# A change to a kernel

A Trainium2 kernel in Tile for eight cores. Each change is traced through the code before it is run; then its result is given, and at the end why.

## The inputs

From the reference program:

~~~python
D_MODEL = 1024
BATCH = 1
SEQ = 256
DEPTH = 1
N_MIXERS = 3
N_LAYERS_A = len(range(0, DEPTH, N_MIXERS))
N_LAYERS_B = len(range(1, DEPTH, N_MIXERS))
N_LAYERS_C = len(range(2, DEPTH, N_MIXERS))
DEEPNORM_ALPHA = (2.0 * DEPTH) ** 0.25
DEEPNORM_BETA = (8.0 * DEPTH) ** -0.25
LN_EPS = 1e-5
A_HEADS = 8
A_HEAD_DIM = D_MODEL // A_HEADS
MOBA_BLOCK = 256
MOBA_TOPK = 3
MOBA_Q_CHUNK = 16
REL_BUCKETS = 32
REL_MAX_DIST = 128
B_GROUPS = 8
B_WIDTH = 2 * D_MODEL
B_CHUNK = 128
C_HEADS = 4
C_KEY_DIM = D_MODEL // 2
C_VAL_DIM = D_MODEL
C_DK = C_KEY_DIM // C_HEADS
C_DV = C_VAL_DIM // C_HEADS
C_GATE_RANK = 16
C_GATE_NORMALIZER = 16.0
C_CHUNK = 64
C_IN_WIDTH = 2 * C_KEY_DIM + 2 * C_VAL_DIM + C_GATE_RANK
N_EXPERTS = 32
TOP_K = 4
D_EXPERT = D_MODEL
SWIGLU_LIMIT = 7.0
SWIGLU_ALPHA = 1.702
MOE_ROW_BLOCK = 128
kernel_name = "hybrid_moba_gmlp_gla_moe_deepnorm"
_drawn_inputs = setup_float32
def setup_float32(seed: int = 0) -> dict:
    key = jax.random.key(0)
    ks = jax.random.split(key, 23)
    f32 = jnp.float32
    D = D_MODEL
    def nrm(k, shape, scale):
        return jax.random.normal(k, shape, f32) * scale
    return {
        "x": nrm(ks[0], (BATCH, SEQ, D), 1.0),
        "rel_bias": nrm(ks[1], (REL_BUCKETS, A_HEADS), 0.5),
        "a_w_in": nrm(ks[2], (N_LAYERS_A, D, 3 * D), D ** -0.5),
        "a_w_out": nrm(ks[3], (N_LAYERS_A, D, D), D ** -0.5 * DEEPNORM_BETA),
        "b_w_in": nrm(ks[4], (N_LAYERS_B, D, 2 * B_WIDTH), D ** -0.5),
        "b_ln_g": 1.0 + nrm(ks[5], (N_LAYERS_B, B_WIDTH), 0.02),
        "b_ln_b": nrm(ks[6], (N_LAYERS_B, B_WIDTH), 0.02),
        "b_w_s": nrm(ks[7], (N_LAYERS_B, B_GROUPS, B_CHUNK, B_CHUNK), B_CHUNK ** -0.5),
        "b_b_s": 1.0 + nrm(ks[8], (N_LAYERS_B, B_GROUPS, B_CHUNK), 0.02),
        "b_w_out": nrm(ks[9], (N_LAYERS_B, B_WIDTH, D), B_WIDTH ** -0.5 * DEEPNORM_BETA),
        "c_w_in": nrm(ks[10], (N_LAYERS_C, D, C_IN_WIDTH), D ** -0.5),
        "c_w_gk_up": nrm(ks[11], (N_LAYERS_C, C_GATE_RANK, C_KEY_DIM), C_GATE_RANK ** -0.5),
        "c_b_gk": nrm(ks[12], (N_LAYERS_C, C_KEY_DIM), 0.1),
        "c_norm_g": 1.0 + nrm(ks[13], (N_LAYERS_C, C_DV), 0.02),
        "c_w_out": nrm(ks[14], (N_LAYERS_C, C_VAL_DIM, D), C_VAL_DIM ** -0.5 * DEEPNORM_BETA),
        "ln_g": 1.0 + nrm(ks[15], (DEPTH, 2, D), 0.02),
        "ln_b": nrm(ks[16], (DEPTH, 2, D), 0.02),
        "moe_w_router": nrm(ks[17], (DEPTH, D, N_EXPERTS), D ** -0.5),
        "moe_b_router": nrm(ks[18], (DEPTH, N_EXPERTS), 0.01),
        "moe_w_gate_up": nrm(ks[19], (DEPTH, N_EXPERTS, D, 2 * D_EXPERT), D ** -0.5),
        "moe_b_gate_up": nrm(ks[20], (DEPTH, N_EXPERTS, 2 * D_EXPERT), 0.01),
        "moe_w_down": nrm(ks[21], (DEPTH, N_EXPERTS, D_EXPERT, D), D_EXPERT ** -0.5 * DEEPNORM_BETA),
        "moe_b_down": nrm(ks[22], (DEPTH, N_EXPERTS, D), 0.01),
    }
def setup_float32(seed=0):
    import zlib
    import numpy as np
    out = dict(_drawn_inputs(seed))
    spreads = {}
    factors = {'moe_b_router': 3.173, 'moe_b_gate_up': 8.0, 'moe_b_down': 8.0}
    for name, (base, spread) in spreads.items():
        noise = np.random.default_rng([zlib.crc32(name.encode()), seed]).standard_normal(out[name].shape)
        drawn = base * np.exp(spread * noise) if base else spread * noise
        out[name] = __import__('jax').numpy.asarray(drawn.astype(out[name].dtype))
    for name, factor in factors.items():
        out[name] = (out[name] * factor).astype(out[name].dtype)
    return out
def setup_inputs():
    return {k: jnp.asarray(v).astype(jnp.bfloat16) for k, v in setup_float32(0).items()}
~~~

## The kernel

This version passes the check below.

~~~python
import math
import numpy as np
import concourse.bass as bass
import concourse.tile as tile
from concourse import mybir
F32 = mybir.dt.float32
BF = mybir.dt.bfloat16
ALU = mybir.AluOpType
ACTF = mybir.ActivationFunctionType
AX = mybir.AxisListType
ALL8 = ("core_a", "core_b", "hbm")
ALPHA = 2.0 ** 0.25
EPS = 1e-5
C = 64
NE = 4
NBUF = 13
def input_shard_spec():
    return {
        "rel_bias": (None, ALL8),
        "a_w_in": (None, "hbm", None),
        "a_w_out": (None, ALL8, None),
        "moe_w_gate_up": (None, ALL8, None, None),
        "moe_b_gate_up": (None, ALL8, None),
        "moe_w_down": (None, ALL8, None, None),
        "moe_b_down": (None, ALL8, None),
    }
def _bucket(n):
    if n < 16:
        return max(n, 0)
    v = np.float32(np.log(np.float32(n) / np.float32(16))) / np.float32(math.log(8.0)) * np.float32(16)
    return min(16 + int(v), 31)
def _onehot():
    oh = np.zeros((33, 384), np.float32)
    for u in range(383):
        n = 255 - u
        if n >= 0:
            oh[_bucket(n), u] = 1
        else:
            oh[32, u] = -1e30
    return oh
def kernel(tc, ins, outs):
    nc = tc.nc
    import ml_dtypes
    from contextlib import ExitStack
    from concourse.libnrt import PhysicalAddress, get_dma_mask_from_physical, logical_to_physical_core_id
    out = outs[0]
    ohdram = nc.inline_tensor(_onehot().astype(ml_dtypes.bfloat16), name="kohot")
    V, A, T, G, SP = nc.vector, nc.scalar, nc.tensor, nc.gpsimd, nc.sync
    es = ExitStack()
    with es:
        es.enter_context(tc.manual_schedule())
        const = es.enter_context(tc.sbuf_pool(name="const", bufs=1))
        shr = es.enter_context(tc.sbuf_pool(name="shr", bufs=1))
        small = es.enter_context(tc.sbuf_pool(name="small", bufs=1))
        wpool = es.enter_context(tc.sbuf_pool(name="wp", bufs=NBUF))
        gqs = const.tile([128, 128], F32, name="gqs")
        sel = const.tile([128, 2, 32], BF, name="sel")
        iota_t = const.tile([128, 256], BF, name="iota")
        qsel = const.tile([4, 128], BF, name="qsel")
        fold = const.tile([128, 48], F32, name="fold")
        ident_t = const.tile([128, 128], BF, name="ident")
        flip_t = const.tile([128, 128], BF, name="flip")
        upper_t = const.tile([128, 128], BF, name="upper")
        ones_t = const.tile([128, 128], BF, name="ones")
        eps2 = const.tile([128, 2], F32, name="eps2")
        mh = const.tile([128, 1], F32, name="mh")
        scr = const.tile([128, 1], F32, name="scr")
        r1 = shr.tile([128, 2, 1024], BF, name="r1")
        HX = 1088
        hx = shr.tile([128, 2, HX], BF, name="hx")
        r3 = [shr.tile([128, 2, 256], BF, name=f"r3{q}") for q in range(4)]
        og = shr.tile([128, 8, 256], BF, name="og")
        rqk = shr.tile([128, 2, 256], BF, name="rqk")
        rv = shr.tile([128, 2, 128], BF, name="rv")
        cc = es.enter_context(tc.collective(
            replica_groups=[list(range(8))],
            shared_outs=[r1[:], hx[:], og[:], rqk[:], rv[:]] + [r[:] for r in r3], sems=9))
        s1, s2, s4, s5, s6 = cc.sems[:5]
        s3 = cc.sems[5:]
        pa = ExitStack()
        att = pa.enter_context(tc.sbuf_pool(name="att", bufs=1))
        rb = small.tile([33, 1], BF, name="rb")
        oh = att.tile([33, 384], BF, name="oh")
        wout = att.tile([128, 1024], BF, name="wout")
        wr = small.tile([128, 4, 2, 32], BF, name="wr")
        V.memset(ones_t[:], 1.0)
        V.memset(rb[32:33, :], 1.0)
        SP.dma_start(out=wout[:], in_=ins["a_w_out"][0])
        A.dma_start(out=rb[0:32, :], in_=ins["rel_bias"][:, :])
        A.dma_start(out=oh[:], in_=ohdram[:, :])
        G.affine_select(ident_t[:], ones_t[:], pattern=[[1, 128]], compare_op=ALU.is_equal, fill=0.0, base=0,
                        channel_multiplier=-1)
        G.affine_select(flip_t[:], ones_t[:], pattern=[[1, 128]], compare_op=ALU.is_equal, fill=0.0, base=-127,
                        channel_multiplier=1)
        G.affine_select(upper_t[:], ones_t[:], pattern=[[1, 128]], compare_op=ALU.is_gt, fill=0.0, base=0,
                        channel_multiplier=-1)
        ident = ident_t[:]
        V.memset(eps2[:, 0:1], 0.0)
        V.memset(eps2[:, 1:2], EPS)
        V.memset(mh[:], -0.5)
        bd = small.tile([8, 4, 2, 256], BF, name="bd")
        V.memset(bd[:], 0.0)
        V.tensor_reduce(fold[:, 0:32], ident.rearrange("p (a b) -> p b a", b=32), AX.X, ALU.add)
        V.tensor_scalar(gqs[:].rearrange("p (a b) -> p a b", b=32),
                        fold[:, 0:32].unsqueeze(1).to_broadcast([128, 4, 32]), 1.0 / 1024, None, ALU.mult)
        V.tensor_reduce(fold[:, 32:48], ident.rearrange("p (a b) -> p b a", b=16), AX.X, ALU.add)
        V.memset(sel[:], 0.0)
        for j in range(2):
            V.tensor_copy(sel[:, j, j::2], fold[:, 32:48])
        V.tensor_copy(qsel[:].rearrange("q (a b) -> q a b", b=32),
                      ident[0:4, 0:4].unsqueeze(2).to_broadcast([4, 4, 32]))
        A.dma_start(out=wr[:], in_=ins["moe_w_router"][0].rearrange("(q p h) e -> p q h e", q=4, h=2))
        pid = nc.partition_id()
        own, oth = bass.ds(pid % 2, 1), bass.ds(1 - pid % 2, 1)
        x_sb = att.tile([128, 2, 512], BF, name="x_sb")
        xv = ins["x"][0].rearrange("(j p) c -> p j c", p=128)
        SP.dma_start(out=x_sb[:], in_=xv[:, :, bass.ds(pid % 2 * 512, 512)])
        wqkv = att.tile([128, 4, 3, 256], BF, name="wqkv")
        win = ins["a_w_in"][0].rearrange("(k p) f -> p k f", p=128)
        for i in range(3):
            SP.dma_start(out=wqkv[:, :, i, :], in_=win[:, :, bass.ds(pid // 2 * 256 + i * 1024, 256)])
        xo = small.tile([128, 256], BF, name="xo")
        for q in range(4):
            G.dma_start(out=xo[32 * q:32 * q + 32, :],
                        in_=ins["x"][0][bass.ds(pid * 32, 32), q * 256:(q + 1) * 256])
        lnq = att.tile([4, 4, 256], BF, name="lnq")
        br = small.tile([1, 32], BF, name="br")
        bgr = small.tile([64, 128], BF, name="bgr")
        toep = att.tile([128, 256], BF, name="toep")
        tape = att.tile([1, 384], BF, name="tape")
        engs = [mybir.EngineType.PE, mybir.EngineType.DVE, mybir.EngineType.Activation, mybir.EngineType.Pool]
        def peers(arm):
            chip0 = arm.logical - arm.logical % 8
            return [logical_to_physical_core_id(chip0 + r, arm.node_id_4, trn_type="TRN2") for r in range(8)]
        wgu, wdn = {}, {}
        flight = []
        def paced(dst, src):
            d = SP.dma_start(out=dst, in_=src)
            if len(flight) >= 4:
                tc.add_manual_dep(
                    d.ins, flight[-4].ins.name,
                    mybir.DependencyInfo(mybir.DependencyClass.Sync, mybir.DependencyReason.DATA),
                    reason="bounded number of weight loads in flight")
            flight.append(d)
        def load_gu(e):
            src = ins["moe_w_gate_up"][0][e].rearrange("(k p) f -> p k f", p=128)
            for hf in range(2):
                for h in range(2):
                    t = wpool.tile([128, 8, 512], BF, name="wt")
                    f0 = h * 1024 + hf * 512
                    for k in range(0, 8, 2):
                        paced(t[:, k:k + 2, :], src[:, k:k + 2, f0:f0 + 512])
                    wgu[e, hf, h] = t
        def load_dn(e):
            src = ins["moe_w_down"][0][e].rearrange("(k p) f -> p k f", p=128)
            for hf in range(2):
                t = wpool.tile([128, 8, 512], BF, name="wt")
                if (e, hf) != (NE - 1, 1):
                    for k in range(0, 8, 2):
                        paced(t[:, k:k + 2, :], src[:, k:k + 2, hf * 512:hf * 512 + 512])
                    for a in range(2):
                        wdn[e, 2 * hf + a] = t[:, :, a * 256:a * 256 + 256]
                else:
                    for a in range(2):
                        c0 = hf * 512 + a * 256
                        for k0, k1 in ((0, 4), (4, 8)) if a == 0 else ((0, 4), (4, 6), (6, 8)):
                            paced(t[:, k0:k1, a * 256:a * 256 + 256], src[:, k0:k1, c0:c0 + 256])
                        wdn[e, 2 * hf + a] = t[:, :, a * 256:a * 256 + 256]
        def load_all():
            load_gu(0)
            for e in range(1, NE):
                load_gu(e)
                load_dn(e - 1)
            load_dn(NE - 1)
        load_all()
        lngb = small.tile([128, 4, 256], F32, name="lngb")
        bgu = small.tile([128, NE, 2, 8], F32, name="bgu")
        h1 = small.tile([128, 256], F32, name="h1")
        z = small.tile([128, 256], F32, name="z")
        zz = small.tile([128, 256], F32, name="zz")
        def residual(n, src):
            w = small.tile([128, 256], F32, name="rw" + n)
            r = small.tile([128, 2, 256], BF, name="rr" + n)
            V.tensor_scalar(w[:], src, ALPHA, None, ALU.mult)
            V.tensor_copy(r[:, 0, :], w[:])
            V.tensor_tensor(r[:, 1, :], w[:], r[:, 0, :], ALU.subtract)
            return r
        def layer_norm(ps, n, gi, psum, tag, dst):
            st = small.tile([128, 2], F32, name="st" + n)
            A.activation(z[:], ps, ACTF.Square, accum_out=st[:, 1:2])
            V.tensor_reduce(st[:, 0:1], ps, AX.X, ALU.add)
            pst = psum.tile([128, 2], F32, name="pst" + n, tag=tag)
            T.matmul(pst[:], gqs[:], st[:], start=True, stop=True)
            mt = small.tile([128, 4], F32, name="mt" + n)
            V.tensor_tensor(mt[:, 0:2], pst[:], eps2[:], ALU.add)
            V.scalar_tensor_tensor(mt[:, 2:3], mt[:, 0:1], mt[:, 0:1], mt[:, 1:2], ALU.mult, ALU.subtract,
                                   reverse1=True)
            G.tensor_tensor(mt[:, 3:4], mt[:, 2:3], mh[:], ALU.pow)
            V.scalar_tensor_tensor(zz[:], ps, mt[:, 0:1], lngb[:, gi, :], ALU.subtract, ALU.mult)
            V.scalar_tensor_tensor(dst, zz[:], mt[:, 3:4], lngb[:, 2 + gi, :], ALU.mult, ALU.add)
        with tc.psum_pool(name="psA", bufs=1) as psA:
            A.activation(scr[:], mh[:], ACTF.Exp)
            wm = psA.tile([128, 128], F32, name="wm", tag="b0")
            def warm(n):
                for _ in range(n):
                    T.matmul(wm[:], ones_t[:], ones_t[:], start=True, stop=True)
            warm(26)
            tp_ps = psA.tile([1, 384], F32, name="tp_ps", tag="b7")
            T.matmul(tp_ps[:], rb[:], oh[:], start=True, stop=True)
            V.tensor_copy(tape[:], tp_ps[:])
            tsrc = tape[:]
            A.dma_start(out=toep[:], in_=bass.AP(tsrc.tensor, tsrc.offset, [list(tsrc.ap[0]), [1, 128], [1, 256]]))
            warm(10)
            xT = att.tile([128, 4, 2, 128], BF, name="xT")
            for j in range(2):
                ps = psA.tile([128, 4, 128], BF, name="xt_ps", tag=f"b{1 + j}")
                for k in range(4):
                    T.transpose(ps[:, k, :], x_sb[:, j, k * 128:(k + 1) * 128], ident)
                (V.tensor_copy if j == 0 else A.copy)(xT[:, :, j, :], ps[:])
            warm(10)
            xTf = xT[:].rearrange("p k j t -> p k (j t)")
            qT_ps = psA.tile([128, 2, 256], F32, name="qT_ps", tag="b3")
            kT_ps = psA.tile([128, 2, 256], F32, name="kT_ps", tag="b4")
            v_ps = psA.tile([128, 2, 2, 128], F32, name="v_ps", tag="b5")
            for i, ps in enumerate((qT_ps, kT_ps)):
                for hd in range(2):
                    for k in range(4):
                        T.matmul(ps[:, hd, :], wqkv[:, k, i, hd * 128:hd * 128 + 128], xTf[:, k, :],
                                 start=k == 0, stop=k == 3)
            for j in range(2):
                for k in range(4):
                    T.matmul(v_ps[:, j].rearrange("p h d -> p (h d)"), xT[:, k, j, :], wqkv[:, k, 2, :],
                             start=k == 0, stop=k == 3)
            scale = 128.0 ** -0.5
            sqk = att.tile([128, 2, 256], BF, name="sqk")
            sv = att.tile([128, 2, 128], BF, name="sv")
            V.tensor_scalar(sqk[:, 0:1, :], qT_ps[:, oth, :], scale, None, ALU.mult)
            A.copy(sqk[:, 1:2, :], kT_ps[:, oth, :])
            A.copy(sv[:].unsqueeze(2), v_ps[:, :, oth, :])
            for arm in tc.SwitchCoreId([mybir.EngineType.Pool]):
                phys = peers(arm)
                rank = arm.logical % 8
                dst = PhysicalAddress.from_phys(phys[rank ^ 1], node_id=arm.node_id_4)
                mask = get_dma_mask_from_physical(phys[rank], phys[rank ^ 1])
                cc.remote_dma(rqk[:], sqk[:], remote_sem=s5, pid=dst.pnc, routing_id=dst.rid, dma_engine_mask=mask)
                cc.remote_dma(rv[:], sv[:], remote_sem=s6, pid=dst.pnc, routing_id=dst.rid, dma_engine_mask=mask)
            inc = bin(mask).count("1")
            G.dma_start(out=lnq[:, 0:2, :], in_=ins["ln_g"][0].rearrange("l (q c) -> q l c", q=4))
            G.dma_start(out=lnq[:, 2:4, :], in_=ins["ln_b"][0].rearrange("l (q c) -> q l c", q=4))
            G.dma_start(out=bgr[:], in_=ins["moe_b_gate_up"][0].rearrange("e (m f) -> (e m) f", f=128))
            G.dma_start(out=br[:], in_=ins["moe_b_router"][:, :])
            for j in range(2):
                G.dma_start(out=bd[4 * j:4 * j + 4, :, j, :],
                            in_=ins["moe_b_down"][0].rearrange("e (q c) -> e q c", q=4))
            warm(24)
            qT = att.tile([128, 256], BF, name="qT")
            kT = att.tile([128, 256], BF, name="kT")
            v = att.tile([128, 2, 128], BF, name="v")
            cc.wait_inc(s5, inc, acquire=[rqk[:]])
            V.scalar_tensor_tensor(qT[:].unsqueeze(1), qT_ps[:, own, :], scale, rqk[:, 0:1, :], ALU.mult, ALU.add)
            V.tensor_tensor(kT[:].unsqueeze(1), kT_ps[:, own, :], rqk[:, 1:2, :], ALU.add)
            s_pss = []
            for j in range(2):
                n = 128 * (j + 1)
                s_ps = psA.tile([128, n], F32, name="s_ps", tag=f"b{6 + j}")
                T.matmul(s_ps[:], qT[:, j * 128:(j + 1) * 128], kT[:, 0:n], start=True, stop=False)
                T.matmul(s_ps[:], flip_t[:], toep[:, 256 - n:256], start=False, stop=True)
                s_pss.append(s_ps)
            warm(12)
            p_sb = [att.tile([128, 128 * (j + 1)], BF, name=f"p{j}") for j in range(2)]
            nm = [small.tile([128, 1], F32, name=f"nm{j}") for j in range(2)]
            sm = [small.tile([128, 1], F32, name=f"sm{j}") for j in range(2)]
            for j in range(2):
                V.tensor_reduce(nm[j][:], s_pss[j][:], AX.X, ALU.max, negate=True)
                A.activation(p_sb[j][:], s_pss[j][:], ACTF.Exp, bias=nm[j][:], scale=1.0, accum_out=sm[j][:])
            cc.wait_inc(s6, inc, acquire=[rv[:]])
            for j in range(2):
                V.reciprocal(sm[j][:], sm[j][:])
                V.tensor_scalar(p_sb[j][:], p_sb[j][:], sm[j][:], None, ALU.mult)
            V.tensor_tensor(v[:].unsqueeze(2), v_ps[:, :, own, :], rv[:].unsqueeze(2), ALU.add)
            pT_ps = psA.tile([128, 3, 128], BF, name="pT_ps", tag="b0")
            T.transpose(pT_ps[:, 0, :], p_sb[0][:], ident)
            T.transpose(pT_ps[:, 1, :], p_sb[1][:, 0:128], ident)
            T.transpose(pT_ps[:, 2, :], p_sb[1][:, 128:256], ident)
            pT = att.tile([128, 3, 128], BF, name="pT")
            V.tensor_copy(pT[:], pT_ps[:])
            o_ps = psA.tile([128, 256], F32, name="o_ps", tag="b3")
            T.matmul(o_ps[:, 0:128], v[:, 0, :], pT[:, 0, :], start=True, stop=True)
            T.matmul(o_ps[:, 128:256], v[:, 0, :], pT[:, 1, :], start=True, stop=False)
            T.matmul(o_ps[:, 128:256], v[:, 1, :], pT[:, 2, :], start=False, stop=True)
            oT = att.tile([128, 256], BF, name="oT")
            V.tensor_copy(oT[:], o_ps[:])
            tpart = att.tile([128, 2, 1024], BF, name="tpart")
            oTv = oT[:].rearrange("d (p j) -> d j p", j=2)
            for j in range(2):
                for h in range(2):
                    ps = psA.tile([128, 512], F32, name="t_ps", tag=f"b{[1, 2, 4, 5][2 * j + h]}")
                    T.matmul(ps[:], oTv[:, j, :], wout[:, h * 512:(h + 1) * 512], start=True, stop=True)
                    (V.tensor_copy if h == 0 else A.copy)(tpart[:, j, h * 512:(h + 1) * 512], ps[:])
            G.iota(iota_t[:], pattern=[[1, 256]], base=1, channel_multiplier=0, allow_small_or_imprecise_dtypes=True)
            V.memset(og[:], 0.0)
            i1 = cc.remote_dma_broadcast_einops(r1[:], tpart[:], remote_sem=s1,
                                                rearrange="R (S p) j c -> S (R p) j c")
            for hf in range(2):
                ps = psA.tile([128, 512], F32, name="ln_ps", tag=f"b{6 + hf}")
                T.matmul(ps[:], qsel[:], lnq[:, 2 * hf:2 * hf + 2, :].rearrange("q a c -> q (a c)"),
                         start=True, stop=True)
                V.tensor_copy(lngb[:, 2 * hf:2 * hf + 2, :].rearrange("q a c -> q (a c)"), ps[:])
            ps = psA.tile([128, NE, 2, 8], BF, name="bg_ps", tag="b3")
            T.transpose(ps[:].rearrange("p e h m -> p (e h m)"), bgr[:], ident[0:64, 0:64])
            V.tensor_copy(bgu[:], ps[:])
            V.tensor_scalar(bgu[:, :, 1, :], bgu[:, :, 1, :], 1.0, None, ALU.add)
            rx = residual("1", xo[:])
            z_ps = psA.tile([128, 256], F32, name="z_ps", tag="b6")
            for s in range(2):
                T.matmul(z_ps[:], ident, rx[:, s, :], start=s == 0, stop=False)
            cc.wait_inc(s1, i1, acquire=[r1[:]])
            for q in range(4):
                for j in range(2):
                    T.matmul(z_ps[32 * q:32 * q + 32, :], sel[:, j, :], r1[:, j, q * 256:(q + 1) * 256],
                             start=False, stop=j == 1)
            layer_norm(z_ps[:], "1", 0, psA, "b7", h1[:])
            hl = att.tile([128, 2, 256], BF, name="hl")
            V.tensor_copy(hl[:, 0, :], h1[:])
            V.tensor_tensor(hl[:, 1, :], h1[:], hl[:, 0, :], ALU.subtract)
            hT_ps = psA.tile([128, 2, 2, 128], BF, name="hT_ps", tag="b3")
            for s in range(2):
                for hh in range(2):
                    T.transpose(hT_ps[:, s, hh, :], hl[:, s, hh::2], ident)
            hT = att.tile([128, 2, 2, 128], BF, name="hT")
            V.tensor_copy(hT[:], hT_ps[:])
            hs = att.tile([32, HX], BF, name="hs")
            for hf in range(2):
                ps = psA.tile([32, 2, 256], F32, name="hs_ps", tag=f"b{1 + hf}")
                for q in range(2):
                    qq = hf * 2 + q
                    T.matmul(ps[:, q, :], ident[:, 32 * qq:32 * qq + 32], hl[:, 0, :], start=True, stop=True)
                A.copy(hs[:, hf * 512:(hf + 1) * 512], ps[:].rearrange("p a c -> p (a c)"))
            lg_ps = psA.tile([32, 32], F32, name="lg_ps", tag="b4")
            T.matmul(lg_ps[:], ones_t[0:1, 0:32], br[:], start=True, stop=False)
            for s in range(2):
                for q in range(4):
                    for hh in range(2):
                        T.matmul(lg_ps[:], hT[:, s, hh, 32 * q:32 * q + 32], wr[:, q, hh, :],
                                 start=False, stop=s + q + hh == 5)
            lg = small.tile([32, 32], F32, name="lg")
            V.tensor_copy(lg[:], lg_ps[:])
            m8 = small.tile([32, 8], F32, name="m8")
            V.max(m8[:], lg[:])
            nm = small.tile([32, 1], F32, name="rnm")
            V.tensor_scalar(nm[:], m8[:, 0:1], -1.0, None, ALU.mult)
            ex = small.tile([32, 32], F32, name="ex")
            A.activation(ex[:], lg[:], ACTF.Exp, bias=nm[:], scale=1.0)
            gt = small.tile([32, 32], F32, name="gt")
            sm = small.tile([32, 1], F32, name="rsm")
            V.scalar_tensor_tensor(gt[:], lg[:], m8[:, 3:4], ex[:], ALU.is_ge, ALU.mult, accum_out=sm[:])
            V.reciprocal(sm[:], sm[:])
            V.tensor_scalar(gt[:], gt[:], sm[:], None, ALU.mult)
            V.tensor_copy(hs[:, 1024:1056], gt[:])
            V.tensor_tensor(hs[:, 1056:1088], gt[:], hs[:, 1024:1056], ALU.subtract)
            i2 = cc.remote_dma_broadcast_einops(hx[:], hs[:], remote_sem=s2,
                                                repeat="R (p j) c -> S (R p) j c", sizes={"p": 16, "j": 2})
            A.activation(scr[0:32, :], mh[0:32, :], ACTF.Sigmoid)
            rh = residual("2", h1[:])
            cc.wait_inc(s2, i2, acquire=[hx[:]])
        pa.close()
        with tc.sbuf_pool(name="moe", bufs=1) as moe, tc.psum_pool(name="psB", bufs=1) as psB:
            gl = moe.tile([128, 2, 4], F32, name="gl")
            g4 = bass.ds(pid * 4 + 1024, 4)
            V.tensor_tensor(gl[:], hx[:, :, bass.ds(pid * 4 + 1024, 4)], hx[:, :, bass.ds(pid * 4 + 1056, 4)], ALU.add)
            mk = moe.tile([128, 2, 4], BF, name="mk")
            V.tensor_scalar(mk[:], gl[:], 0.0, None, ALU.is_gt)
            glb = moe.tile([128, 2, 4], BF, name="glb")
            V.tensor_copy(glb[:], gl[:])
            pc_ps = psB.tile([128, 4, 4], F32, name="pc_ps", tag="y0")
            pos_ps = pc_ps[:, 0:2, :]
            cnt_ps = pc_ps[0:1, 2:4, :]
            T.matmul(pos_ps.rearrange("p j e -> p (j e)"), upper_t[:], mk[:].rearrange("p j e -> p (j e)"),
                     start=True, stop=False)
            T.matmul(pos_ps[:, 1, :], ones_t[:], mk[:, 0, :], start=False, stop=True)
            T.matmul(cnt_ps.rearrange("p j e -> p (j e)"), ones_t[:, 0:1], mk[:].rearrange("p j e -> p (j e)"),
                     start=True, stop=True)
            gtt_ps = psB.tile([8, 128], BF, name="gtt_ps", tag="y1")
            T.transpose(gtt_ps[:], glb[:].rearrange("p j e -> p (j e)"), ident)
            gT = moe.tile([8, 128], BF, name="gT")
            A.copy(gT[:], gtt_ps[:])
            f_ps = {}
            for q in range(4):
                f_ps[q] = psB.tile([128, 2, 256], F32, name="f_ps", tag=f"f{q}")
                T.matmul(f_ps[q][:].rearrange("p j c -> p (j c)"), gT[:],
                         bd[:, q, :, :].rearrange("e j c -> e (j c)"), start=True, stop=False)
            posm = moe.tile([128, 2, 4], F32, name="posm")
            V.scalar_tensor_tensor(posm[:], pos_ps, 1.0, mk[:], ALU.add, ALU.mult)
            S = moe.tile([128, 2, 4, C], BF, name="S")
            SG = moe.tile([128, 2, 4, C], BF, name="SG")
            iob = iota_t[:, 0:C].unsqueeze(1).to_broadcast([128, 8, C])
            Sv = S[:].rearrange("p j e s -> p (j e) s")
            SGv = SG[:].rearrange("p j e s -> p (j e) s")
            V.tensor_tensor(Sv, iob, posm[:].rearrange("p j e -> p (j e)").unsqueeze(2).to_broadcast([128, 8, C]),
                            ALU.is_equal)
            G.tensor_tensor(SGv, Sv, gl[:].rearrange("p j e -> p (j e)").unsqueeze(2).to_broadcast([128, 8, C]),
                            ALU.mult)
            cnt = moe.tile([1, 8], F32, name="cnt")
            V.tensor_copy(cnt[:, 4:8], cnt_ps[:, 0, :])
            V.tensor_tensor(cnt[:, 0:4], cnt_ps[:, 1, :], cnt[:, 4:8], ALU.add)
            V.tensor_reduce(cnt[:, 4:5], cnt[:, 0:4], AX.X, ALU.max)
            cnti = moe.tile([1, 5], mybir.dt.int32, name="cnti")
            V.tensor_copy(cnti[:], cnt[:, 0:5])
            xg = moe.tile([128, 8, NE, C], BF, name="xg")
            for kk in range(4):
                ps = psB.tile([128, 2, NE * C], F32, name="xg_ps", tag=["hg", "hu", "y0", "y1"][kk])
                for a in range(2):
                    k = kk * 2 + a
                    for j in range(2):
                        T.matmul(ps[:, a, :], hx[:, j, k * 128:(k + 1) * 128],
                                 S[:, j, :, :].rearrange("p e s -> p (e s)"), start=j == 0, stop=j == 1)
                (V.tensor_copy if kk % 2 == 0 else A.copy)(
                    xg[:, 2 * kk:2 * kk + 2, :, :].rearrange("p a e s -> p a (e s)"), ps[:])
            aTs = {}
            def act(e, hf, ps):
                ms = slice(4 * hf, 4 * hf + 4)
                g = moe.tile([128, 4, C], F32, name="g", bufs=2)
                u = moe.tile([128, 4, C], F32, name="u", bufs=2)
                sg = moe.tile([128, 4, C], F32, name="sg", bufs=2)
                V.tensor_tensor(g[:], ps[:, 0], bgu[:, e, 0, ms].unsqueeze(2).to_broadcast([128, 4, C]), ALU.add)
                V.tensor_tensor(u[:], ps[:, 1], bgu[:, e, 1, ms].unsqueeze(2).to_broadcast([128, 4, C]), ALU.add)
                V.tensor_scalar(g[:], g[:], 7.0, None, ALU.min)
                A.activation(sg[:], g[:], ACTF.Sigmoid, scale=1.702)
                V.tensor_scalar(u[:], u[:], 8.0, -6.0, ALU.min, ALU.max)
                V.tensor_tensor(u[:], u[:], g[:], ALU.mult)
                V.tensor_tensor(aTs[e][:, ms, :], u[:], sg[:], ALU.mult)
            def gate_up(e, only=None):
                if only in (None, 0):
                    aTs[e] = moe.tile([128, 8, C], BF, name="aT", bufs=3)
                for hf in range(2) if only is None else [only]:
                    ps = psB.tile([128, 2, 4, C], F32, name="hps", tag=["hg", "hu"][hf])
                    for h in range(2):
                        for m in range(4):
                            for k in range(8):
                                T.matmul(ps[:, h, m, :], wgu[e, hf, h][:, k, m * 128:(m + 1) * 128],
                                         xg[:, k, e, :], start=k == 0, stop=k == 7)
                    act(e, hf, ps)
            def down(e, yps, r0, q, ks=8):
                for k in range(ks):
                    T.matmul(yps[q // 2][r0:r0 + C, (q % 2) * 256:(q % 2) * 256 + 256], aTs[e][:, k, :],
                             wdn[e, q][:, k, :], start=k == 0, stop=k == ks - 1)
            def evac(yps, q):
                ysb = moe.tile([128, 256], BF, name="ysb", bufs=4)
                A.copy(ysb[:], yps[q // 2][:, (q % 2) * 256:(q % 2) * 256 + 256])
                return ysb
            def combine(q, ysb, pr, stop=False):
                for j in range(2):
                    T.matmul(f_ps[q][:, j, :], GT[:, pr, j, :], ysb[:], start=False, stop=stop and j == 1)
            gate_up(0)
            gt_ps = psB.tile([128, 2, 2, 128], BF, name="gt_ps", tag="y0")
            for pr in range(2):
                for j in range(2):
                    T.transpose(gt_ps[:, pr, j, :], SG[:, j, 2 * pr:2 * pr + 2, :].rearrange("p e s -> p (e s)"),
                                ident)
            GT = moe.tile([128, 2, 2, 128], BF, name="GT")
            A.copy(GT[:].rearrange("p a j t -> p (a j t)"), gt_ps[:].rearrange("p a j t -> p (a j t)"))
            gate_up(1)
            yps = [psB.tile([128, 512], F32, name="yps", tag=f"y{h}") for h in range(2)]
            for q in range(4):
                down(0, yps, 0, q)
            most = nc.values_load(cnti[0:1, 4:5], engines=engs, min_val=0, max_val=256)
            with tc.If(most > C, preferred_fallthrough_block=False, label="ovf"):
                cnts = [nc.values_load(cnti[0:1, e:e + 1], engines=engs, min_val=0, max_val=256) for e in range(NE)]
                with tc.sbuf_pool(name="ovf", bufs=1) as ov:
                    for e in range(NE):
                        with tc.If(cnts[e] > C):
                            overflow(nc, ov, psB, ins, e, dict(
                                posm=posm, gl=gl, iota=iota_t[:], ident=ident, hx=hx, bgu=bgu, f_ps=f_ps))
            gate_up(2)
            for q in range(4):
                down(1, yps, C, q)
            ys = [evac(yps, q) for q in range(4)]
            gate_up(3, 0)
            for q in range(4):
                combine(q, ys[q], 0)
            gate_up(3, 1)
            yps = [psB.tile([128, 512], F32, name="yps", tag=f"y{h}") for h in range(2)]
            down(2, yps, 0, 0)
            down(2, yps, 0, 1)
            KD = 2
            at_ps = psB.tile([128, KD, 128], BF, name="at_ps", tag="hg")
            for i in range(KD):
                T.transpose(at_ps[C:128, i, :], aTs[3][:, 8 - KD + i, :], ident)
            at = moe.tile([128, KD, 128], BF, name="at")
            A.copy(at[C:128], at_ps[C:128])
            down(2, yps, 0, 2)
            ag_ps = psB.tile([128, KD, 256], F32, name="ag_ps", tag="hu")
            for i in range(KD):
                T.matmul(ag_ps[:, i, :], at[C:128, i, :], GT[C:128, 1].rearrange("p j t -> p (j t)"),
                         start=True, stop=True)
            ag = moe.tile([128, KD, 256], BF, name="ag")
            V.tensor_copy(ag[:], ag_ps[:])
            down(2, yps, 0, 3)
            z2_ps = psB.tile([128, 256], F32, name="z2_ps", tag="hg")
            for s in range(2):
                T.matmul(z2_ps[:], ident, rh[:, s, :], start=s == 0, stop=False)
            incs = []
            def send(q):
                fq = moe.tile([128, 2, 256], BF, name=f"fq{q}")
                V.tensor_copy(fq[:, 0, :], f_ps[q][:, 0, :])
                A.copy(fq[:, 1, :], f_ps[q][:, 1, :])
                incs.append(cc.remote_dma_broadcast_einops(
                    r3[q][:], fq[:], remote_sem=s3[q], rearrange="R (S p) j c -> S (R p) j c"))
            down(3, yps, C, 0)
            y0 = evac(yps, 0)
            down(3, yps, C, 1)
            y1 = evac(yps, 1)
            combine(0, y0, 1, stop=True)
            send(0)
            down(3, yps, C, 2)
            y2 = evac(yps, 2)
            combine(1, y1, 1, stop=True)
            send(1)
            down(3, yps, C, 3, ks=8 - KD)
            y3 = evac(yps, 3)
            combine(2, y2, 1, stop=True)
            send(2)
            combine(3, y3, 1)
            for i in range(KD):
                for j in range(2):
                    T.matmul(f_ps[3][:, j, :], ag[:, i, j * 128:j * 128 + 128], wdn[3, 3][:, 8 - KD + i, :],
                             start=False, stop=i == KD - 1 and j == 1)
            send(3)
            for q in range(4):
                cc.wait_inc(s3[q], incs[q], acquire=[r3[q][:]])
                for j in range(2):
                    T.matmul(z2_ps[32 * q:32 * q + 32, :], sel[:, j, :], r3[q][:, j, :], start=False,
                             stop=j == 1)
            ob = moe.tile([128, 256], BF, name="ob")
            layer_norm(z2_ps[:], "2", 1, psB, "y1", ob[:])
            for arm in tc.SwitchCoreId([mybir.EngineType.Pool]):
                phys = peers(arm)
                dst = PhysicalAddress.from_phys(phys[0], node_id=arm.node_id_4)
                masks = [get_dma_mask_from_physical(p, phys[0]) for p in phys]
                rank = arm.logical % 8
                cc.remote_dma(og[:, rank, :], ob[:], remote_sem=s4, pid=dst.pnc, routing_id=dst.rid,
                              dma_engine_mask=masks[rank])
                if rank == 0:
                    cc.wait_inc(s4, sum(bin(m).count("1") for m in masks), acquire=[og[:]])
            ov = out[0].rearrange("(r i) (q c) -> q i r c", i=32, q=4)
            for q in range(4):
                [SP, A][q % 2].dma_start(out=ov[q], in_=og[32 * q:32 * q + 32, :, :])
def overflow(nc, ov, psB, ins, e, t):
    V, A, T, G = nc.vector, nc.scalar, nc.tensor, nc.gpsimd
    N = 256 - C
    posm, gl, ident, hx, bgu, f_ps = (t[k] for k in ("posm", "gl", "ident", "hx", "bgu", "f_ps"))
    chunks = [(0, 128), (128, N - 128)]
    S = ov.tile([128, 2, N], BF, name="oS")
    SG = ov.tile([128, 2, N], BF, name="oSG")
    for j in range(2):
        V.tensor_scalar(S[:, j, :], t["iota"][:, C:256], posm[:, j, e:e + 1], None, ALU.is_equal)
        V.tensor_scalar(SG[:, j, :], S[:, j, :], gl[:, j, e:e + 1], None, ALU.mult)
    GT = ov.tile([128, 2, 2, 128], BF, name="oGT")
    gps = psB.tile([128, 2, 2, 128], BF, name="ogps", tag="hg")
    for ci, (c0, n) in enumerate(chunks):
        for j in range(2):
            T.transpose(gps[0:n, ci, j, :], SG[:, j, c0:c0 + n], ident)
        V.tensor_copy(GT[0:n, ci], gps[0:n, ci])
    xg = ov.tile([128, 8, N], BF, name="oxg")
    for k in range(8):
        ps = psB.tile([128, N], F32, name="oxps", tag=["hg", "hu"][k % 2])
        for j in range(2):
            T.matmul(ps[:], hx[:, j, k * 128:(k + 1) * 128], S[:, j, :], start=j == 0, stop=j == 1)
        V.tensor_copy(xg[:, k, :], ps[:])
    aT = ov.tile([128, 8, N], BF, name="oaT")
    wsrc = ins["moe_w_gate_up"][0][e].rearrange("(k p) f -> p k f", p=128)
    for i in range(4):
        w = ov.tile([128, 2, 8, 256], BF, name="owt")
        for h in range(2):
            G.dma_start(out=w[:, h], in_=wsrc[:, :, h * 1024 + i * 256:h * 1024 + i * 256 + 256])
        for m in range(2):
            mm = 2 * i + m
            pss = [psB.tile([128, N], F32, name="ohps", tag=tg) for tg in ("hg", "hu")]
            for h in range(2):
                for k in range(8):
                    T.matmul(pss[h][:], w[:, h, k, m * 128:(m + 1) * 128], xg[:, k, :], start=k == 0, stop=k == 7)
            g = ov.tile([128, N], F32, name="og_")
            u = ov.tile([128, N], F32, name="ou_")
            sg = ov.tile([128, N], F32, name="osg")
            V.tensor_scalar(g[:], pss[0][:], bgu[:, e, 0, mm:mm + 1], 7.0, ALU.add, ALU.min)
            V.tensor_scalar(u[:], pss[1][:], bgu[:, e, 1, mm:mm + 1], 8.0, ALU.add, ALU.min)
            V.tensor_scalar(u[:], u[:], -6.0, None, ALU.max)
            A.activation(sg[:], g[:], ACTF.Sigmoid, scale=1.702)
            V.tensor_tensor(u[:], u[:], g[:], ALU.mult)
            V.tensor_tensor(aT[:, mm, :], u[:], sg[:], ALU.mult)
    dsrc = ins["moe_w_down"][0][e].rearrange("(k p) f -> p k f", p=128)
    for q in range(4):
        w = ov.tile([128, 2, 8, 256], BF, name="owt")
        G.dma_start(out=w[:, 0], in_=dsrc[:, :, q * 256:q * 256 + 256])
        ys = ov.tile([128, 2, 256], BF, name="oys")
        for ci, (c0, n) in enumerate(chunks):
            yps = psB.tile([128, 256], F32, name="oyps", tag=["hg", "hu"][ci])
            for k in range(8):
                T.matmul(yps[0:n, :], aT[:, k, c0:c0 + n], w[:, 0, k, :], start=k == 0, stop=k == 7)
            V.tensor_copy(ys[0:n, ci, :], yps[0:n, :])
        for j in range(2):
            for ci, (c0, n) in enumerate(chunks):
                T.matmul(f_ps[q][:, j, :], GT[0:n, ci, j, :], ys[0:n, ci, :], start=False, stop=False)
~~~

## The check

Each version is built for the chip and then run in the instruction-level simulator with its race detector on. The run must end, and the outputs must be finite and agree with the reference within bounds. A version can fail by a data race, a semaphore race, a deadlock, NaN or inf, wrong values, a read of memory that it has not written, or a refusal by the build. The simulator fills memory that was never written with NaN and refuses most reads of bytes that still belong to an earlier tile. Tile gives a tile its slot at its first write; tiles of one tag take their slots in the order in which the code first writes them, while other ready work may be reordered; a deadlock over slots is found when the kernel is built.

## Change 1, to the kernel above

~~~diff
--- before.py
+++ after.py
@@ -86,6 +86,9 @@
         V.memset(ones_t[:], 1.0)
         V.memset(rb[32:33, :], 1.0)
         SP.dma_start(out=wout[:], in_=ins["a_w_out"][0])
+        w00 = wpool.tile([128, 8, 512], BF, name="wt")
+        SP.dma_start(out=w00[:, 0:2, :],
+                     in_=ins["moe_w_gate_up"][0][0].rearrange("(k p) f -> p k f", p=128)[:, 0:2, 0:512])
         A.dma_start(out=rb[0:32, :], in_=ins["rel_bias"][:, :])
         A.dma_start(out=oh[:], in_=ohdram[:, :])
         G.affine_select(ident_t[:], ones_t[:], pattern=[[1, 128]], compare_op=ALU.is_equal, fill=0.0, base=0,
@@ -146,9 +149,10 @@
             src = ins["moe_w_gate_up"][0][e].rearrange("(k p) f -> p k f", p=128)
             for hf in range(2):
                 for h in range(2):
-                    t = wpool.tile([128, 8, 512], BF, name="wt")
+                    first = (e, hf, h) == (0, 0, 0)
+                    t = w00 if first else wpool.tile([128, 8, 512], BF, name="wt")
                     f0 = h * 1024 + hf * 512
-                    for k in range(0, 8, 2):
+                    for k in range(2 if first else 0, 8, 2):
                         paced(t[:, k:k + 2, :], src[:, k:k + 2, f0:f0 + 512])
                     wgu[e, hf, h] = t
         def load_dn(e):
@@ -278,6 +282,7 @@
                 V.reciprocal(sm[j][:], sm[j][:])
                 V.tensor_scalar(p_sb[j][:], p_sb[j][:], sm[j][:], None, ALU.mult)
             V.tensor_tensor(v[:].unsqueeze(2), v_ps[:, :, own, :], rv[:].unsqueeze(2), ALU.add)
+            rx = residual("1", xo[:])
             pT_ps = psA.tile([128, 3, 128], BF, name="pT_ps", tag="b0")
             T.transpose(pT_ps[:, 0, :], p_sb[0][:], ident)
             T.transpose(pT_ps[:, 1, :], p_sb[1][:, 0:128], ident)
@@ -298,9 +303,9 @@
                     T.matmul(ps[:], oTv[:, j, :], wout[:, h * 512:(h + 1) * 512], start=True, stop=True)
                     (V.tensor_copy if h == 0 else A.copy)(tpart[:, j, h * 512:(h + 1) * 512], ps[:])
             G.iota(iota_t[:], pattern=[[1, 256]], base=1, channel_multiplier=0, allow_small_or_imprecise_dtypes=True)
-            V.memset(og[:], 0.0)
             i1 = cc.remote_dma_broadcast_einops(r1[:], tpart[:], remote_sem=s1,
                                                 rearrange="R (S p) j c -> S (R p) j c")
+            G.memset(og[:], 0.0)
             for hf in range(2):
                 ps = psA.tile([128, 512], F32, name="ln_ps", tag=f"b{6 + hf}")
                 T.matmul(ps[:], qsel[:], lnq[:, 2 * hf:2 * hf + 2, :].rearrange("q a c -> q (a c)"),
@@ -310,7 +315,6 @@
             T.transpose(ps[:].rearrange("p e h m -> p (e h m)"), bgr[:], ident[0:64, 0:64])
             V.tensor_copy(bgu[:], ps[:])
             V.tensor_scalar(bgu[:, :, 1, :], bgu[:, :, 1, :], 1.0, None, ALU.add)
-            rx = residual("1", xo[:])
             z_ps = psA.tile([128, 256], F32, name="z_ps", tag="b6")
             for s in range(2):
                 T.matmul(z_ps[:], ident, rx[:, s, :], start=s == 0, stop=False)
@@ -384,11 +388,6 @@
             T.transpose(gtt_ps[:], glb[:].rearrange("p j e -> p (j e)"), ident)
             gT = moe.tile([8, 128], BF, name="gT")
             A.copy(gT[:], gtt_ps[:])
-            f_ps = {}
-            for q in range(4):
-                f_ps[q] = psB.tile([128, 2, 256], F32, name="f_ps", tag=f"f{q}")
-                T.matmul(f_ps[q][:].rearrange("p j c -> p (j c)"), gT[:],
-                         bd[:, q, :, :].rearrange("e j c -> e (j c)"), start=True, stop=False)
             posm = moe.tile([128, 2, 4], F32, name="posm")
             V.scalar_tensor_tensor(posm[:], pos_ps, 1.0, mk[:], ALU.add, ALU.mult)
             S = moe.tile([128, 2, 4, C], BF, name="S")
@@ -416,6 +415,11 @@
                                  S[:, j, :, :].rearrange("p e s -> p (e s)"), start=j == 0, stop=j == 1)
                 (V.tensor_copy if kk % 2 == 0 else A.copy)(
                     xg[:, 2 * kk:2 * kk + 2, :, :].rearrange("p a e s -> p a (e s)"), ps[:])
+            f_ps = {}
+            for q in range(4):
+                f_ps[q] = psB.tile([128, 2, 256], F32, name="f_ps", tag=f"f{q}")
+                T.matmul(f_ps[q][:].rearrange("p j c -> p (j c)"), gT[:],
+                         bd[:, q, :, :].rearrange("e j c -> e (j c)"), start=True, stop=False)
             aTs = {}
             def act(e, hf, ps):
                 ms = slice(4 * hf, 4 * hf + 4)
@@ -429,7 +433,7 @@
                 V.tensor_scalar(u[:], u[:], 8.0, -6.0, ALU.min, ALU.max)
                 V.tensor_tensor(u[:], u[:], g[:], ALU.mult)
                 V.tensor_tensor(aTs[e][:, ms, :], u[:], sg[:], ALU.mult)
-            def gate_up(e, only=None):
+            def gate_up(e, only=None, fill=0):
                 if only in (None, 0):
                     aTs[e] = moe.tile([128, 8, C], BF, name="aT", bufs=3)
                 for hf in range(2) if only is None else [only]:
@@ -437,11 +441,15 @@
                     for h in range(2):
                         for m in range(4):
                             for k in range(8):
+                                if fill and h == 1 and m == 0 and k in (2, 4, 6):
+                                    keep_warm(fill)
                                 T.matmul(ps[:, h, m, :], wgu[e, hf, h][:, k, m * 128:(m + 1) * 128],
                                          xg[:, k, e, :], start=k == 0, stop=k == 7)
                     act(e, hf, ps)
-            def down(e, yps, r0, q, ks=8):
+            def down(e, yps, r0, q, ks=8, fill=0):
                 for k in range(ks):
+                    if fill and k in (2, 4, 6):
+                        keep_warm(fill)
                     T.matmul(yps[q // 2][r0:r0 + C, (q % 2) * 256:(q % 2) * 256 + 256], aTs[e][:, k, :],
                              wdn[e, q][:, k, :], start=k == 0, stop=k == ks - 1)
             def evac(yps, q):
@@ -478,17 +486,22 @@
             gate_up(3, 0)
             for q in range(4):
                 combine(q, ys[q], 0)
-            gate_up(3, 1)
+            zt = psB.tile([128, 512], F32, name="zt", tag="hg")
+            z2_ps = zt[:, 0:256]
+            def keep_warm(n):
+                for _ in range(n):
+                    T.matmul(zt[:, 256:384], ones_t[:], ones_t[:], start=True, stop=True)
+            gate_up(3, 1, fill=8)
             yps = [psB.tile([128, 512], F32, name="yps", tag=f"y{h}") for h in range(2)]
-            down(2, yps, 0, 0)
+            down(2, yps, 0, 0, fill=4)
             down(2, yps, 0, 1)
             KD = 2
-            at_ps = psB.tile([128, KD, 128], BF, name="at_ps", tag="hg")
+            at_ps = psB.tile([128, KD, 128], BF, name="at_ps", tag="hu")
             for i in range(KD):
                 T.transpose(at_ps[C:128, i, :], aTs[3][:, 8 - KD + i, :], ident)
             at = moe.tile([128, KD, 128], BF, name="at")
             A.copy(at[C:128], at_ps[C:128])
-            down(2, yps, 0, 2)
+            down(2, yps, 0, 2, fill=5)
             ag_ps = psB.tile([128, KD, 256], F32, name="ag_ps", tag="hu")
             for i in range(KD):
                 T.matmul(ag_ps[:, i, :], at[C:128, i, :], GT[C:128, 1].rearrange("p j t -> p (j t)"),
@@ -496,17 +509,13 @@
             ag = moe.tile([128, KD, 256], BF, name="ag")
             V.tensor_copy(ag[:], ag_ps[:])
             down(2, yps, 0, 3)
-            z2_ps = psB.tile([128, 256], F32, name="z2_ps", tag="hg")
-            for s in range(2):
-                T.matmul(z2_ps[:], ident, rh[:, s, :], start=s == 0, stop=False)
             incs = []
             def send(q):
                 fq = moe.tile([128, 2, 256], BF, name=f"fq{q}")
-                V.tensor_copy(fq[:, 0, :], f_ps[q][:, 0, :])
-                A.copy(fq[:, 1, :], f_ps[q][:, 1, :])
+                (A.copy if q == 3 else V.tensor_copy)(fq[:], f_ps[q][:])
                 incs.append(cc.remote_dma_broadcast_einops(
                     r3[q][:], fq[:], remote_sem=s3[q], rearrange="R (S p) j c -> S (R p) j c"))
-            down(3, yps, C, 0)
+            down(3, yps, C, 0, fill=6)
             y0 = evac(yps, 0)
             down(3, yps, C, 1)
             y1 = evac(yps, 1)
@@ -520,19 +529,21 @@
             y3 = evac(yps, 3)
             combine(2, y2, 1, stop=True)
             send(2)
-            combine(3, y3, 1)
             for i in range(KD):
                 for j in range(2):
                     T.matmul(f_ps[3][:, j, :], ag[:, i, j * 128:j * 128 + 128], wdn[3, 3][:, 8 - KD + i, :],
-                             start=False, stop=i == KD - 1 and j == 1)
+                             start=False, stop=False)
+            combine(3, y3, 1, stop=True)
             send(3)
+            for s in range(2):
+                T.matmul(z2_ps, ident, rh[:, s, :], start=s == 0, stop=False)
             for q in range(4):
                 cc.wait_inc(s3[q], incs[q], acquire=[r3[q][:]])
                 for j in range(2):
                     T.matmul(z2_ps[32 * q:32 * q + 32, :], sel[:, j, :], r3[q][:, j, :], start=False,
                              stop=j == 1)
             ob = moe.tile([128, 256], BF, name="ob")
-            layer_norm(z2_ps[:], "2", 1, psB, "y1", ob[:])
+            layer_norm(z2_ps, "2", 1, psB, "y1", ob[:])
             for arm in tc.SwitchCoreId([mybir.EngineType.Pool]):
                 phys = peers(arm)
                 dst = PhysicalAddress.from_phys(phys[0], node_id=arm.node_id_4)
~~~

### Trace

1. Hunks in order.
 - `w00`: first `wt` tile taken early; an SP DMA fills k 0:2.
 - `load_gu`: reuses `w00` for (0,0,0) and loads k 2..7.
 - `rx = residual("1", ...)` moves ahead of the `pT_ps` transposes.
 - `og` memset moves from Vector before the `s1` broadcast to Pool after it.
 - `f_ps` start matmuls move behind the `xg` loop (tags f0..f3).
 - `gate_up`/`down` gain `fill`, calling `keep_warm`.
 - `zt` [128,512] F32 takes tag `hg`; `z2_ps = zt[:, 0:256]`; the warm matmuls hit columns 256:384.
 - `at_ps` moves from `hg` to `hu`.
 - `send` uses one copy, on Scalar for q=3.
 - `combine(3, y3, 1, stop=True)` goes after the `ag` matmuls; the z2 start pair goes after `send(3)`.

2. `w00`. Does every k get written once? The early DMA writes k 0:2 from columns 0:512; for (0,0,0) `f0 = 0`, so the source is the same. `range(2, 8, 2)` gives k=2,4,6, covering 2:8. `wgu[0,0,0] = t` is `w00`, so gate_up(0) reads all eight k.

3. Slots of `wt`. The code makes 4 x 4 gate/up and 4 x 2 down tiles, 24 in all, as before; `w00` is still the first by first write. With 13 slots, loads run gu0 (4), gu1 (4), dn0 (2), gu2 (4): tile 14 is the last of gu2 and needs `w00` freed by gate_up(0). The inputs for gate_up(0) on SP, its weights in the first four tiles apart, are `x_sb`, `wqkv` and `wout`, all issued before `load_all`. No slot cycle forms. In `paced`, `flight` merely lacks the first DMA; the index -4 is guarded by `len(flight) >= 4`.

4. `rx` early. Who writes `xo`? Four Pool DMAs before the loads, waiting on no Vector work beyond the early memset of `ones_t`, which the `affine_select` calls ahead of them on Pool read. Vector may wait for them at the new place, but they depend on nothing it does later. The tiles `rw1`, `rr1` live in `small`, with the same names and one use, and z_ps still reads `rx` afterwards. Closed.

5. `G.memset(og[:], 0.0)`: can a peer's final write into core 0's `og` overtake it? The peer write is `cc.remote_dma(og[:, rank, :], ob[:], ...)`, after its `s3` waits. Merely being issued before `send` on Pool proves little: the Trainium skill's GPSIMD page says consecutive Pool instructions do not hold one another back across the Q7 cores, and that completion gates only what waits on the semaphore. So a wait is needed.
 The wait is in `layer_norm(z_ps[:], "1", ...)`: `G.tensor_tensor(mt[:, 3:4], ..., ALU.pow)` follows the memset on Pool, and the Vector `scalar_tensor_tensor` reading `mt[:, 3:4]` waits for Pool's count, which includes the memset's increment. That Vector result is `h1`, then `hl`, then `hs`, the source of the `s2` broadcast. Each peer waits `cc.wait_inc(s2, i2, ...)` before its MoE part and hence before its `og` write. The memset on core 0 is therefore ordered before every peer's write.

6. Other readers of `og`: the final SP and Scalar DMAs read it as a local tile, so Tile orders them behind the Pool write. Memset of SBUF is a legal Pool operation and touches no PSUM. Placed behind the broadcast on the same queue, it reads nothing of `tpart` or `r1`.

7. `f_ps` moved. Who touches f0..f3 between the old and new places? The xg loop uses hg, hu, y0, y1 only. First later users are `overflow` (inside the `If`) and `combine`, both after the new place. `gT` was copied from `gtt_ps` before; xg's kk=3 reuses y1 after that copy, and kk=2 reuses y0 after Vector's reads for `posm` and `cnt`, which come earlier on Vector than the xg copies. Tags remain y0, y1, f0..f3, hg, hu: eight banks.

8. `keep_warm` name and calls. It is defined after `gate_up(3, 0)`; calls before that have fill=0 and short-circuit. The first real call is gate_up(3,1,fill=8), at h=1, m=0, k=2.

9. Bank `hg`. The previous holder is `hps` of gate_up(3,0), read by Vector in `act`. `zt`'s first write waits for that release; that `act` needs only matmuls already issued. Does a warm matmul with `start=True` spoil another group? Per the skill's PSUM page it clears bits over its own 2 KiB bank in the quadrants written. Groups open meanwhile are `hps` in hu, `yps` in y0/y1, and f0..f3: other banks. At k=2 in `down(3, yps, C, 0, fill=6)` the open group is in y0. Nothing in hg is open.

10. z2 in `zt`. The last warm call is in `down(3, ..., 0)`; the z2 start pair comes after `send(3)`, so none intervenes. s=0 with start clears the bank's bits and overwrites columns 0:256 on all 128 partitions; s=1 and the `sel` matmuls on quadrants 32q accumulate. Columns 256:384 are never read. `layer_norm` reads only the 256 written columns, as an AP, and `z2_ps[32 * q:32 * q + 32, :]` slices that AP to [32,256].

11. Tag `hu`: hps of gate_up(3,1), then `at_ps`, then `ag_ps`. `at_ps` waits for Vector's act, whose product aTs[3] the transposes need anyway. `ag_ps` waits for `A.copy(at[C:128], ...)`, issued before it; it reads `at` too. Scalar's copy depends on nothing later. Rows C:128 are written and read alike. No cycle.

12. `send` and f_ps[3]. `fq[:]` and `f_ps[q][:]` are both [128,2,256]; Vector or Scalar may read PSUM and write bf16 SBUF. For q=3 the ag terms (start False) precede combine; f_ps[3] had its start at the bias matmul, so all terms add in either order. The stop now falls on combine's j=1, the last write. `incs` still appends 0..3. `ysb` has bufs=4: the earlier `ys` were consumed by combine(q, ys[q], 0).

13. Weighing: no fault found. The riskiest new access is the Pool memset of `og`, closed by Vector's read of the Pool-computed `mt[:, 3:4]` ahead of the `s2` broadcast. Next is `zt` shared with z2, closed by the z2 start pair standing after the last `keep_warm`. The broadcast's internals are not printed, but the chain through `s2` does not rest on them beyond the wait on `hs`. The forecast is a pass.

Verdict before the run: it passes the check (chance of passing: 86 in 100).

### Result

The version passed the check.

## Why change 1 passed

A near version failed with a data race:

~~~text
concourse.bass_interp.WorkerRaceCondition: Worker process crashed during simulation: 1 (exit code 1)
Worker 1 raised bass_rust.RaceCondition: Multi-core race on og_126: prior op issued by core 0, current op issued by core 1 (detected on core 0)
WRITE(og_126) without proper synchronization with prior op WRITE(og_126) which is core 0 Pool instruction #23, but this WRITE is only synchronized with core 0 Pool instructions through #22.
Prior Instruction I-1663 :  PL Memset out=[dt.bfloat16@og_126_set:[[2048, 128], [1, 2048]]] mode=Const constant=0  update:S[Pool_88]++1 layer=timed_kernel
[cut]
~~~

From that version to this one:

~~~diff
--- before.py
+++ after.py
@@ -306,4 +306,5 @@
             i1 = cc.remote_dma_broadcast_einops(r1[:], tpart[:], remote_sem=s1,
                                                 rearrange="R (S p) j c -> S (R p) j c")
+            G.memset(og[:], 0.0)
             for hf in range(2):
                 ps = psA.tile([128, 512], F32, name="ln_ps", tag=f"b{6 + hf}")
@@ -405,5 +406,4 @@
             cnti = moe.tile([1, 5], mybir.dt.int32, name="cnti")
             V.tensor_copy(cnti[:], cnt[:, 0:5])
-            G.memset(og[:], 0.0)
             xg = moe.tile([128, 8, NE, C], BF, name="xg")
             for kk in range(4):
~~~

The riskiest place is `G.memset(og[:], 0.0)`. It clears core 0's buffer, and every core later pushes its result there with `cc.remote_dma(og[:, rank, :], ob[:], ...)`. The code must order core 0's memset before core 1's write.

Here the next Pool compute instruction is `G.tensor_tensor(mt[:, 3:4], ..., ALU.pow)` of the first layer norm. Vector reads `mt[:, 3:4]` to make `h1`, so it waits for a Pool count that covers the memset. `h1` feeds `hl`, then `hs`, the source of the `s2` broadcast. A peer's reads of `hx` wait for the count on `s2`, and its `ob` is computed from `hx`. The chain closes.

The near version placed the memset beside `cnti`, after the `s2` exchange. The message says core 1's write is synchronized with core 0's Pool only "through #22", while the memset is "#23". Instruction #22 is likely the `SGv` product, which reaches peers through `GT`, `combine` and `send`. No result of a Pool compute instruction after the memset enters a message to peers: the second `ALU.pow` comes only after core 0's `send(3)`. Being issued on Pool ahead of the sends gave no order.

That being issued on Pool ahead of the sends gave no order here comes from the message; the Trainium skill's GPSIMD page agrees that completion gates only what waits on the semaphore. Chip behaviour: not run.

The trace in hindsight. The forecast was right. Step 5 decided it: it named the `ALU.pow` result read by Vector ahead of the `s2` broadcast, and it refused to count issue order on Pool as protection. The near run confirms both points. One statement there is false: "Each peer waits `cc.wait_inc(s2, i2, ...)` before its MoE part". That call executes nothing by default; in the MoE part it is the later reads of `hx` that wait. The chain survives, because `ob` depends on `hx`. The counts hold: 24 `wt` tiles, tile 14 last of gu2. The pass also settles, for the simulator, the shared `zt` bank of steps 9 and 10, and, for the build, the slot question of step 3. Step 13 left the broadcast's internals open as not printed.

To carry over. When the clearing of a buffer that peers write is moved to another engine or a later place, find what orders it ahead of the peers' writes, such as a later compute result of that engine that is waited for and feeds a message the peers consume before writing. Issue ahead of a send on the same Pool queue is not that wait.
